# A change to a kernel

A Trainium2 kernel in Tile. Each change is traced through the code before it is run; then its result is given, and at the end why.

## The inputs

From the reference program:

~~~python
D_MODEL = 1024
BATCH = 1
SEQ = 1024
DEPTH = 1
DEC_BATCH = 8
DEC_SEQ = 8
PAST_LEN = 4096
PAGE_SIZE = 128
N_HEADS = 8
N_KV_HEADS = 2
HEAD_DIM = 64
GQA_GROUP = N_HEADS // N_KV_HEADS
WINDOW = 128
ATTN_WIDTH = N_HEADS * HEAD_DIM
KV_WIDTH = N_KV_HEADS * HEAD_DIM
SCALE = HEAD_DIM ** -0.5
HG_HEADS = 4
HG_DK = 128
HG_DV = 128
HG_KEY_WIDTH = HG_HEADS * HG_DK
HG_WIDTH = HG_HEADS * HG_DV
HG_CHUNK = 64
MIX_WIDTH = ATTN_WIDTH + HG_WIDTH
IN_SPLITS = [ATTN_WIDTH, KV_WIDTH, KV_WIDTH, HG_KEY_WIDTH, HG_KEY_WIDTH, HG_WIDTH, HG_WIDTH]
IN_WIDTH = sum(IN_SPLITS)
D_FF = 2816
EPS = 1e-6
kernel_name = "hymba_swa_sink_hgrn2_macaron_step"
_drawn_inputs = setup_inputs
def setup_inputs(seed: int = 0) -> dict:
    key = jax.random.key(seed)
    ks = jax.random.split(key, 24)
    f32 = jnp.float32
    win_buf = min(WINDOW, PAST_LEN)
    def nrm(k, shape, scale):
        return jax.random.normal(k, shape, f32) * scale
    def gain(k, shape):
        return 1.0 + 0.02 * jax.random.normal(k, shape, f32)
    return {
        "x_prompt": nrm(ks[0], (BATCH, SEQ, D_MODEL), 1.0),
        "x_sample": nrm(ks[1], (DEC_BATCH, DEC_SEQ, D_MODEL), 1.0),
        "cache_k_win": nrm(ks[2], (DEPTH, DEC_BATCH, win_buf, N_KV_HEADS, HEAD_DIM), 1.0),
        "cache_v_win": nrm(ks[3], (DEPTH, DEC_BATCH, win_buf, N_KV_HEADS, HEAD_DIM), 1.0),
        "state_hgrn": nrm(ks[4], (DEPTH, DEC_BATCH, HG_HEADS, HG_DK, HG_DV), 0.5),
        "w_in": nrm(ks[5], (DEPTH, D_MODEL, IN_WIDTH), D_MODEL ** -0.5),
        "b_in": nrm(ks[6], (DEPTH, IN_WIDTH), 0.02),
        "attn_sinks": nrm(ks[7], (DEPTH, N_HEADS), 0.5),
        "attn_out_norm": gain(ks[8], (DEPTH, ATTN_WIDTH)),
        "hg_lb_logits": nrm(ks[9], (DEPTH + 1, HG_KEY_WIDTH), 0.1),
        "hg_out_norm": gain(ks[10], (DEPTH, HG_DV)),
        "w_out": nrm(ks[11], (DEPTH, MIX_WIDTH, D_MODEL), MIX_WIDTH ** -0.5),
        "ffn1_w_gu": nrm(ks[12], (DEPTH, D_MODEL, 2 * D_FF), D_MODEL ** -0.5),
        "ffn1_w_down": nrm(ks[13], (DEPTH, D_FF, D_MODEL), D_FF ** -0.5),
        "ffn2_w_gu": nrm(ks[14], (DEPTH, D_MODEL, 2 * D_FF), D_MODEL ** -0.5),
        "ffn2_w_down": nrm(ks[15], (DEPTH, D_FF, D_MODEL), D_FF ** -0.5),
        "norm_ffn1_pre": gain(ks[16], (DEPTH, D_MODEL)),
        "norm_ffn1_post": gain(ks[17], (DEPTH, D_MODEL)),
        "norm_mix_pre": gain(ks[18], (DEPTH, D_MODEL)),
        "norm_mix_post": gain(ks[19], (DEPTH, D_MODEL)),
        "norm_ffn2_pre": gain(ks[20], (DEPTH, D_MODEL)),
        "norm_ffn2_post": gain(ks[21], (DEPTH, D_MODEL)),
    }
def setup_inputs(seed=0):
    import zlib
    import numpy as np
    out = dict(_drawn_inputs(seed))
    spreads = {}
    factors = {'attn_sinks': 8.0,
     'attn_out_norm': 18.904,
     'hg_out_norm': 26.673,
     'norm_ffn1_pre': 3.224,
     'norm_ffn1_post': 4.64,
     'norm_mix_post': 11.33,
     'norm_ffn2_pre': 20.51,
     'norm_ffn2_post': 34.126}
    for name, (base, spread) in spreads.items():
        noise = np.random.default_rng([zlib.crc32(name.encode()), seed]).standard_normal(out[name].shape)
        drawn = base * np.exp(spread * noise) if base else spread * noise
        out[name] = __import__('jax').numpy.asarray(drawn.astype(out[name].dtype))
    for name, factor in factors.items():
        out[name] = (out[name] * factor).astype(out[name].dtype)
    return out
~~~

## The kernel

This version passes the check below. Parts that the changes do not touch are left out, as marked.

~~~python
from contextlib import ExitStack, nullcontext
import concourse.bass as bass
import concourse.tile as tile
from concourse import mybir
from concourse._compat import with_exitstack
from concourse.masks import make_identity
F32 = mybir.dt.float32
F32R = mybir.dt.float32r
I32 = mybir.dt.int32
U8 = mybir.dt.uint8
BF16 = mybir.dt.bfloat16
AF = mybir.ActivationFunctionType
# ... lines 13 to 15 left out
P = 128
D = 1024
# ... lines 18 to 34 left out
NRAW = 3
# ... lines 36 to 40 left out
def tile_step(ctx: ExitStack, tc: tile.TileContext, A: dict, O: list):
    nc = tc.nc
    V, S, G, PE = nc.vector, nc.scalar, nc.gpsimd, nc.tensor
    cp = ctx.enter_context(tc.tile_pool(name="cp", bufs=1))
    pp = ctx.enter_context(tc.tile_pool(name="pp", bufs=1))
    ps = ctx.enter_context(tc.tile_pool(name="ps", bufs=1, space=PSUM))
    dr = ctx.enter_context(tc.tile_pool(name="dr", bufs=1, space=DRAM))
    cnt = [0]
    def uid(s):
        cnt[0] += 1
        return f"{s}_{cnt[0]}"
    def mmbank(s="mm"):
        return ps.tile([P, 512], F32, tag="mm", bufs=4, name=uid(s))
    def axbank(s="ax"):
        return ps.tile([P, 512], F32, tag="ax", bufs=4, name=uid(s))
    def hslot(n):
        w = WIDTH[n]
        return pp.tile([P, 4, w], F32R, tag=f"h{w}", bufs=8 if w == 384 else 4, name=uid("h"))
    def big(dt=F32, shape=(P, 4, 384)):
        return pp.tile(list(shape), dt, tag="big", bufs=12, name=uid("big"))
    class Ahead:
        def __init__(self, loads, n=2):
            self.loads, self.ready, self.n = list(loads), [], n
        def fill(self, n=None):
            while self.loads and len(self.ready) < (self.n if n is None else n):
                self.ready.append(self.loads.pop(0)())
# ... lines 67 to 71 left out
    def rawslot(shape=(P, KC, P)):
        return pp.tile(list(shape), F32, tag="raw", bufs=NRAW, name=uid("raw"))
# ... lines 74 to 76 left out
    def tick():
        for name in list(streams):
# ... lines 79 to 85 left out
    def need(name):
        st = streams.pop(name, None)
        if st is not None:
            for _ in st[0]:
# ... lines 90 to 117 left out
    def mix_consts():
# ... lines 119 to 123 left out
        G.affine_select(band, band, pattern=[[1, 256]], compare_op=ALU.is_ge, fill=NEG,
                        base=0, channel_multiplier=-1)
        G.affine_select(band, band, pattern=[[-1, 256]], compare_op=ALU.is_ge, fill=NEG,
# ... lines 127 to 131 left out
        tmp = pp.tile([P, 8, P], I32, tag="big", bufs=12, name="mtmp")
        tf = pp.tile([P, 8, P], F32, tag="big", bufs=12, name="mtmpf")
        col, row, x = tmp[:, 0], tmp[:, 1], tmp[:, 2]
        G.iota(col, pattern=[[1, P]], base=0, channel_multiplier=0)
        G.iota(row, pattern=[[0, P]], base=0, channel_multiplier=1)
# ... lines 137 to 143 left out
        for i, h in enumerate(LEVELS[2:]):
# ... lines 145 to 152 left out
        tm2 = pp.tile([P, 4, 136], I32, tag="big", bufs=12, name="mtmp2")
        tf2 = pp.tile([P, 4, 136], F32, tag="big", bufs=12, name="mtmpf2")
        G.iota(tm2[:, 0], pattern=[[1, 136]], base=0, channel_multiplier=0)
        V.tensor_copy(tf2[:, 0], tm2[:, 0])
        G.iota(tm2[:, 1, 0:1], pattern=[[0, 1]], base=0, channel_multiplier=1)
# ... lines 158 to 174 left out
    def rsqrt(y, x, wk):
        t, q = wk
        def square():
            if y.shape[-1] == 1:
# ... lines 179 to 188 left out
    def root(y, x):
        G.tensor_tensor(y, x, mhalf[:y.shape[0], :y.shape[-1]], op=ALU.pow)
    def small():
        return pp.tile([P, 4, 8], F32, tag="small", bufs=10, name=uid("sm"))
    made = {}
    def split(hi, lo, src, lo_eng=None):
        made['S'] = S.copy(hi, src).ins
        (lo_eng or V).tensor_tensor(lo, src, hi.bitcast(F32), op=ALU.subtract)
    def load_w(src, pool, tag, bufs, shape=(P, KC, P)):
        raw = rawslot(shape)
        nc.sync.dma_start(raw, src)
        hi = pool.tile(list(shape), F32R, tag=tag, bufs=bufs, name=uid(tag + "h"))
        lo = pool.tile(list(shape), F32R, tag=tag, bufs=bufs, name=uid(tag + "l"))
        split(hi, lo, raw)
# ... lines 203 to 205 left out
    def load_up(w, c0):
        return load_w(wsrc(w, c0), pp, "wsp", 8)
    def mm3(out, a, b, first, last, resume=False):
        PE.matmul(out, a[0], b[0], start=first, stop=False, skip_group_check=resume)
        PE.matmul(out, a[0], b[1], start=False, stop=False, skip_group_check=resume)
        return PE.matmul(out, a[1], b[0], start=False, stop=last, skip_group_check=resume).ins
# ... lines 212 to 216 left out
    def proj_tok(banks, wt, h, n, ks):
        for i, bank in enumerate(banks):
            r = rows_of(n, i)
            for k2, k in enumerate(ks):
# ... lines 221 to 227 left out
    def tmp2(name, shape=(P, 512)):
        return pp.tile(list(shape), F32, tag="t2", bufs=8, name=uid(name))
    def mean_root(ss, dst=None):
        w = ss.shape[-1]
# ... lines 232 to 234 left out
        made = PE.matmul(x, omean, ss, start=True, stop=True)
# ... lines 236 to 238 left out
        V.tensor_tensor(t, x, t, op=ALU.mult)
        V.scalar_tensor_tensor(y, t, -3.0 * RS ** 2, y, op0=ALU.add, op1=ALU.mult)
        S.activation(t, y, AF.Square)
        V.tensor_tensor(t, x, t, op=ALU.mult)
# ... lines 243 to 250 left out
    def bcast_steps(part, w, out, add=None):
        ss = tmp2("ss")
        for d in range(KC):
# ... lines 254 to 258 left out
            sum_squares(G if add else V, ss[:, :w], sq[:, :w], d)
# ... lines 260 to 268 left out
        out.append(rb)
        yield
    def post_t(y, xsrc, gpost, xdst=None):
# ... lines 272 to 276 left out
        for d in range(KC):
# ... lines 278 to 281 left out
            G.tensor_tensor(part(d), part(d), xt[:, :w], op=ALU.add)
# ... lines 283 to 287 left out
    def pre_t(y, gpre, h):
# ... lines 289 to 294 left out
        for d in range(KC):
# ... lines 296 to 299 left out
            split(hi, lo, t[:, :w], G)
# ... lines 301 to 333 left out
    def post_n(n, y, sm, xsrc, xdst=None):
        def load(i):
            t = [tmp2("xt") for _ in range(2)]
# ... lines 337 to 352 left out
    def pre_n(n, y, gpre, h, dst):
# ... lines 354 to 371 left out
        for d in range(KC):
            bank = axbank("tr")
            for i in range(3):
                r = rows_of(n, i)
                PE.transpose(bank[:, i * P:i * P + r], y[d // 4][:r, i, (d % 4) * P:(d % 4) * P + P],
# ... lines 377 to 388 left out
        V.tensor_tensor(lo, src, hi.bitcast(F32), op=ALU.subtract)
# ... lines 390 to 404 left out
    def pre_s(n, y, gpre, part, SF, dst=None):
# ... lines 406 to 417 left out
        for kh in range(2):
            a = big()
            part[n].append(a)
            for k in range(4):
                bank = axbank("tr")
                for i in range(3):
                    PE.transpose(bank[:, i * P:(i + 1) * P], y[kh][:, i, k * P:(k + 1) * P], ident)
# ... lines 425 to 437 left out
        V.tensor_tensor(s1, a21, a22, op=ALU.add)
        yield
        V.tensor_tensor(s2, s1, a11, op=ALU.subtract)
        yield from factor(SF, 6, s2)
        V.tensor_tensor(a21, a11, a21, op=ALU.subtract)
        yield from factor(SF, 5, s1)
        V.tensor_tensor(a12, a12, s2, op=ALU.subtract)
# ... lines 445 to 453 left out
        for hf in range(2):
# ... lines 455 to 458 left out
    def load_first(ws):
        w = WIDTH[0]
        x = [big(F32, (P, 4, w)), big(F32, (P, 4, w))]
        raws = [big(F32, (P, KC, P)) for _ in ws]
# ... lines 463 to 480 left out
    def pre_first(x, gpre, h, raws, wts):
        w = WIDTH[0]
        spare = axbank()
        for _ in range(WARM):
            warm = PE.matmul(spare[:, :P], ones, ones, start=True, stop=True).ins
        tiles = [None] * len(raws)
        h[0] = new_h(0)
        last = {"PE": warm}
# ... lines 489 to 495 left out
        def weight(n, k, m, e="V"):
            if k == 0:
                tiles[n] = [pp.tile([P, KC, P], F32R, tag="wsp", bufs=8, name=uid("w")) for _ in range(2)]
# ... lines 499 to 502 left out
            with after(e):
                order(e, (V if e == "V" else G).tensor_tensor(lo[:, ks], raw[:, ks], hi[:, ks].bitcast(F32),
# ... lines 505 to 511 left out
                order("V", V.scalar_tensor_tensor(lo, x_part(d), g, hi.bitcast(F32), op0=ALU.mult, op1=ALU.subtract))
        def products(bank, n, ks):
            for k in ks:
                with after("PE"):
                    last["PE"] = mm3(bank[:, :w], (tiles[n][0][:, k, :], tiles[n][1][:, k, :]), hcol(h[0], k, w),
# ... lines 517 to 527 left out
        for k in (0, 4):
# ... lines 529 to 533 left out
            weight(1, k, 4, "G" if k else "V")
# ... lines 535 to 550 left out
        with after("PE"), after("V"), after("S"):
            made = mean_root(ss, rb)
        order("PE", made[0])
# ... lines 554 to 566 left out
    def make_ffn(wgu, wdn, h, tag):
# ... lines 568 to 616 left out
        def factor(u, m):
# ... lines 618 to 626 left out
            if m == 6:
                comb("t1", b12, b11)
                src = comb("t2", b22, sm_["t1"])
            elif m == 7:
                src = comb("t3", b22, b12)
            elif m == 4:
                src = comb("t4", b21, sm_["t2"])
            else:
                src = {1: b11, 2: b21, 3: b22, 5: sm_.get("t1"), 8: b12}[m]
            if m in (1, 2, 3, 8):
                w = pp.tile([P, 2, 512], F32R, tag="wsp", bufs=8, name=uid("w"))
            else:
                w = f.pool.tile([P, 2, 512], F32R, tag="wf", bufs=4, name=uid("w"))
            split(w[:, 0], w[:, 1], src)
# ... lines 641 to 687 left out
        def right_load(u):
            k = f.units[u - 1][0]
            t1, t2_ = [big(F32, (P, 3, 512)) for _ in range(2)]
# ... lines 691 to 705 left out
        def in_place(m, k, t):
            if m in halves:
                hi = pp.tile([P, 512], F32R, tag="t2", bufs=8, name=uid("fh"))
                split(hi, t.bitcast(F32R), t)
# ... lines 710 to 725 left out
        def begin(units):
# ... lines 727 to 735 left out
            for i, (kind, u, m) in enumerate(st):
                if kind == "p" and m in (1, 2, 6, 5, 7):
                    f.todo.append((i, u, m))
# ... lines 739 to 742 left out
        def prepare(i):
            while f.todo and f.todo[0][0] <= i + AHEAD:
                _, u, m = f.todo.pop(0)
                factor(u, m)
        def up(hooks={}):
            for i, (kind, u, m) in enumerate(f.steps):
# ... lines 749 to 767 left out
        def begin_down():
            W[0] = Ahead([lambda k=k, hf=hf: load_w(wdn[k * 256:(k + 1) * 256, hf * 512:hf * 512 + 512].rearrange(
                "(k p) m -> p k m", p=P), pp, "wsp", 8, (P, 2, 512)) for hf in range(2) for k in range(NK)])
            def act(k):
                t = kept_tile(k).rearrange("p (k l) w -> p k l w", k=2)[:, :, :, :WIDTH[0]]
                raw = f.pool.tile([P, 2, WIDTH[0]], F32, tag="wf", bufs=4, name=uid("ar"))
                nc.sync.dma_start(raw, acts[:, 2 * k:2 * k + 2])
                split(t[:, :, 1], t[:, :, 0], raw)
# ... lines 776 to 779 left out
        def down(last=None):
# ... lines 781 to 785 left out
            for hf in range(2):
                banks = [mmbank() for _ in range(4)]
                for kp in range(NK):
                    wt = W[0].next()
                    if hf == 0:
                        kept.append(AC[0].next())
# ... lines 792 to 794 left out
                    for i, bank in enumerate(banks):
# ... lines 796 to 806 left out
        def begin_pair(ms, inner):
            def weight(m, ks):
                n, k0 = len(ks), ks[0]
                if m in halves:
                    hi, lo = [pp.tile([P, 2, 512], F32R, tag="wsp", bufs=8, name=uid("w")) for _ in range(2)]
# ... lines 812 to 821 left out
                hi, lo = [pp.tile([P, 2, 512], F32R, tag="wsp", bufs=8, name=uid("w")) for _ in range(2)]
                split(hi[:, :n], lo[:, :n], raw[:, :n])
                return hi, lo
            def act(m, ks):
                n, k0 = len(ks), ks[0]
                t = hslot(1).rearrange("p (k l) w -> p k l w", k=2)
                if inner:
                    raw = f.pool.tile([P, 2, 384], F32, tag="wf", bufs=4, name=uid("ar"))
                else:
                    raw = pp.tile([P, 2, 384], F32, tag="h384", bufs=8, name=uid("ar"))
                nc.sync.dma_start(raw[:, :n], FA[:, k0:k0 + n, SLOT[m]])
                split(t[:, :n, 1], t[:, :n, 0], raw[:, :n])
# ... lines 834 to 838 left out
        def put(m, i, bank):
# ... lines 840 to 844 left out
            elif m == 6:
                V.tensor_tensor(y1[1][:, i], bank, y1[0][:, i], op=ALU.add)
                G.tensor_copy(y2[0][:, i], y1[1][:, i])
# ... lines 848 to 854 left out
            elif m == 7:
                add(y2[0])
                G.tensor_tensor(y2[1][:, i], y2[1][:, i], y2[0][:, i], op=ALU.add)
            else:
                add(y2[0])
        def pair(ms, inner=True, each=None, last=None, late=1):
            if ms not in W:
                begin_pair(ms, inner)
            for m in ms:
                if m in (1, 6, 5):
                    for n in {1: (1,), 6: (1, 2), 5: (2,)}[m]:
                        f.ys.setdefault(n, []).append(big(F32, (P, 3, 512)))
                banks = [mmbank() for _ in range(3)]
                cut = len(GROUPS) - (late if m == ms[-1] else 1)
                for gs in [GROUPS[g:g + 1] for g in range(cut)] + [GROUPS[cut:]]:
# ... lines 870 to 873 left out
                    for i, bank in enumerate(banks):
                        ts = slice(i * P, (i + 1) * P)
                        for g, ks in enumerate(gs):
                            if i == 0:
                                ops.append((W[ms].next(), AC[ms].next()))
                            wt, a = ops[g]
                            for k2, k in enumerate(ks):
# ... lines 881 to 888 left out
                    for _ in gs:
# ... lines 890 to 901 left out
    def mixing(tp, h):
        w_in, w_out = A["w_in"], A["w_out"][0]
        def t2(shape=(P, 512)):
            return tmp2("t2", shape)
# ... lines 906 to 910 left out
        of = tmp2("own", (P, 4, 32))
        G.memset(of, 1.0)
        G.affine_select(of, of, pattern=[[-8, 4], [1, 32]], compare_op=ALU.is_ge, fill=0.0, base=0,
                        channel_multiplier=0)
        G.affine_select(of, of, pattern=[[8, 4], [-1, 32]], compare_op=ALU.is_ge, fill=0.0, base=7,
                        channel_multiplier=0)
        G.tensor_copy(own, of)
        Z, KX, VN, MT, M = {}, {}, {}, {}, {}
# ... lines 919 to 923 left out
        def w_in_units(n):
# ... lines 925 to 935 left out
            kx = KX[n] = tp.tile([P, 512], F32, tag="kx", bufs=2, name=uid("kx"))
            vn = VN[n] = tp.tile([P, 4, P], F32, tag="vn", bufs=2, name=uid("vn"))
            if n == 0:
                G.memset(kx[:, 64:P], 0.0)
            else:
                q0 = P * NPB[n - 1]
                G.tensor_copy(kx[:, :P], KX[n - 1][:, q0:q0 + P])
                G.tensor_copy(vn[:, 0], VN[n - 1][:, NPB[n - 1]])
            tr(Z_K, kx[:, P:P + w])
            vt = t2()
# ... lines 946 to 950 left out
            for i in range(nb):
                r = rows_of(n, i)
                PE.transpose(bank[:r, i * P:(i + 1) * P], vt[:, i * P:i * P + r], ident)
# ... lines 954 to 973 left out
            banks = [mmbank() for _ in range(nb)]
            if n == 0:
                both_parts = []
                for kh in range(2):
                    t = pp.tile([P, 4, 2, NS], F32R, tag="t2", bufs=8, name=uid("hs"))
                    for l in range(2):
                        S.copy(t[:, :, l], h[0][l][kh][:, :, 256:320])
                    both_parts.append(t)
            for kk in range(4):
                wt = load_w(A["w_val"][kk].rearrange("p (k m) -> p k m", k=2), pp, "wsp", 8, (P, 2, 512))
                proj_tok(banks[:NPB[n]], wt, h[n], n, (2 * kk, 2 * kk + 1))
                if n == 0:
                    for k2 in range(2):
                        k = 2 * kk + k2
                        st = both_parts[k // 4][:, k % 4].rearrange("p l t -> p (l t)")
                        for l in range(2):
                            PE.matmul(banks[2], st, wt[l][:, k2], start=k == 0 and l == 0, stop=k == KC - 1 and l == 1)
# ... lines 991 to 994 left out
            if n == 0:
                t = t2()
                S.copy(t[:NS], banks[2][NS:])
                G.tensor_tensor(t[:NS], t[:NS], bhi[:NS], op=ALU.add)
# ... lines 999 to 1010 left out
        def finish_attn(n, o, r, sl):
# ... lines 1012 to 1020 left out
            for c in range(4):
                PE.transpose(b4[:, c, :r], o[:r, c * P:(c + 1) * P], ident[:r, :r])
            put_mix(n, 0, sl, b4[:, :, :r])
            yield
        def attn_block(n, b):
# ... lines 1026 to 1028 left out
            of_ = t2()
# ... lines 1030 to 1037 left out
            for pr in range(2):
                pt, banks = [], [axbank("sc")[:, :384].rearrange("p (i c) -> p i c", i=2) for _ in range(2)]
                for i in range(2):
                    for hq in halves:
                        k0 = b * P + 64 * hq
                        for g in range(2):
                            PE.matmul(banks[g][rows(hq), i, cs],
                                      zq[rows(g), 2 * pr + i, b * P + 64 * hq:b * P + 64 * hq + 64],
                                      kx[rows(g), k0 + cs.start:k0 + cs.stop], start=True, stop=True)
                for g in range(2):
                    pt.append(t2())
                    p = pt[g][:, 64:448].rearrange("p (i c) -> p i c", i=2)
                    G.memset(pt[g][rows(0), 448:], 0.0)
                    G.memset(pt[g][rows(1), :64], 0.0)
# ... lines 1052 to 1068 left out
                pT, tb2 = [], [axbank("pT").rearrange("p (g i s q) -> p g i s q", g=2, i=2, s=2) for _ in range(2)]
                for i in range(2):
                    for g in range(2):
                        for slot, at in ((0, (0, 64)), (1, (128, -64))):
                            for hq in halves:
                                if not first or slot != hq:
                                    c = 64 + 192 * i + at[hq]
                                    PE.transpose(tb2[hq][:, g, i, slot], pt[g][rows(hq), c:c + P],
                                                 ident[rows(hq), rows(hq)])
                for hq in halves:
                    t = t2((P, 2, 2, 2, 64))
                    ss = slice(1 - hq, 2 - hq) if first else slice(0, 2)
                    (S.copy if hq else V.tensor_copy)(t[:, :, :, ss], tb2[hq][:, :, :, ss])
                    pT.append(t)
                yield
                ob = [axbank("pv")[:, :256].rearrange("p (i h q) -> p i h q", i=2, h=2) for _ in range(2)]
                for turn in TURNS:
                    for g in range(2):
                        for par, (hq, blk) in enumerate(turn):
                            if (hq, blk) in pieces:
                                alone = (hq, blk) in ((0, 1), (1, 1))
                                PE.matmul(ob[par][rows(g), :, hq], vn[rows(par), b + (blk + hq) // 2, rows(g)],
# ... lines 1091 to 1105 left out
            tb = axbank("pvT")
            for m in range(4):
                PE.transpose(tb[:, m * P:(m + 1) * P], of_[:, m * P:(m + 1) * P], ident)
            o = t2()
            V.tensor_tensor(o.rearrange("p (g m d) -> p m g d", g=2, m=4),
                            tb.rearrange("p (m g d) -> p m g d", m=4, g=2),
                            mx[:, 3].rearrange("p (g m) -> p m g", g=2).unsqueeze(3).to_broadcast([P, 4, 2, 64]),
                            op=ALU.mult)
            yield from finish_attn(n, o, P, slice(b * P, (b + 1) * P))
        def intra(n, res):
            z, w, pw = Z[n], WIDTH[n], NPB[n] * P
            K, Q, f = [z[i] for i in ("k", "hq", "f")]
            pool_d = big()
            D = pool_d.rearrange("p a t -> p (a t)")
            At = big(F32, (P, 3, 4, P))
            G.memset(At, 0.0)
            C = tp.tile([P, 3, 4, 32], F32, tag="cm", bufs=1, name=uid("cm"))
            Ds, off = [f[:, :, :w]], 0
            for h in (1, 2, 4, 8, 16, 32, 64):
                nx = (w if h <= 4 else pw) // (2 * h)
                Dv = Ds[-1][:, :, :2 * nx].rearrange("p a (x e) -> p a x e", e=2)
                Ds.append(D[:, off:off + 4 * nx].rearrange("p (a x) -> p a x", a=4))
                G.tensor_tensor(Ds[-1], Dv[:, :, :, 0], Dv[:, :, :, 1], op=ALU.mult)
                off += 4 * nx
            def parts(h):
                return [(P, slice(0, 3))] if n else [(P, slice(0, 2))] + ([(NS, slice(2, 3))] if h <= 4 else [])
            def blocks(s, h):
                b5 = axbank(s)[:, :384].rearrange("p (b a t) -> p b a t", b=3, a=4)
                for r, bs in parts(h):
                    for b in range(bs.start, bs.stop):
                        for a in range(4):
                            for i in range(r // 32):
                                cs = slice(b * P + 32 * i, b * P + 32 * i + 32)
                                PE.matmul(b5[32 * i:32 * i + 32, b, a], K[:, a, cs], Q[:, a, cs],
# ... lines 1140 to 1142 left out
            for r, bs in parts(1):
                V.tensor_tensor(C[:r, bs], b5[:r, bs], ident32[:r].unsqueeze(1).unsqueeze(1).to_broadcast(
                    [r, bs.stop - bs.start, 4, 32]), op=ALU.mult)
            V.tensor_tensor(Q[:, :, :w], Q[:, :, :w], f[:, :, :w], op=ALU.mult)
            yield
            for h in reversed(LEVELS):
                if h <= 16:
                    b5 = blocks("lv", h)
                    for r, bs in parts(h):
                        nb = 4 * (bs.stop - bs.start)
                        V.copy_predicated(C[:r, bs].rearrange("p b a t -> p (b a) t"),
                                          lmask[h][:r].unsqueeze(1).to_broadcast([r, nb, 32]),
                                          b5[:r, bs].rearrange("p b a t -> p (b a) t"))
                        if (r, h) in ((NS, 4), (P, 16)):
                            for i in range(r // 32):
                                ds = slice(32 * i, 32 * i + 32)
                                G.tensor_copy(At[ds, bs, :, ds], C[ds, bs])
                elif h == 64:
                    b4 = axbank("l64")[:, :NPB[n] * 128].rearrange("p (b a t) -> p b a t", b=NPB[n], a=2)
                    for b in range(NPB[n]):
                        for a in range(4):
                            hf = slice(64 * (a % 2), 64 * (a % 2) + 64)
                            PE.matmul(b4[hf, b, a // 2], K[:, a, b * P:b * P + 64], Q[:, a, b * P + 64:b * P + P],
# ... lines 1166 to 1168 left out
                else:
                    per = 3
                    for b0 in range(0, NPB[n], per):
                        bs = range(b0, min(b0 + per, NPB[n]))
                        b4 = axbank(f"l{h}")[:, :per * 4 * h].rearrange("p (b a t) -> p b a t", b=per, a=4)
                        for b in bs:
                            for a in range(4):
                                for c in range(0, P, 2 * h):
                                    t = b * P + c
                                    PE.matmul(b4[c:c + h, b - b0, a], K[:, a, t:t + h],
                                              Q[:, a, t + h:t + 2 * h], start=True, stop=True)
# ... lines 1180 to 1183 left out
                Qv, Kv = [t[:, :, :cols].rearrange("p a (x u) -> p a x u", u=2 * h) for t in (Q, K)]
                Dv = Ds.pop(0)[:, :, :2 * nx].rearrange("p a (x e) -> p a x e", e=2)
                V.tensor_tensor(Qv[:, :, :, h:], Qv[:, :, :, h:], Dv[:, :, :, 0:1].to_broadcast([P, 4, nx, h]),
                                op=ALU.mult)
                for xs in [slice(0, 1), slice(1, nx)] if h == 64 else [slice(0, nx)]:
                    G.tensor_tensor(Kv[:, :, xs, :h], Kv[:, :, xs, :h],
                                    Dv[:, :, xs, 1:2].to_broadcast([P, 4, xs.stop - xs.start, h]), op=ALU.mult)
# ... lines 1191 to 1193 left out
            res.update(At=At, Q=Q, K=K, D=Ds[0], D8=Ds8)
        def finish_hgrn(n, bank, r, c0):
            sm = small()
            o = t2((P, 4, P))
# ... lines 1198 to 1202 left out
            V.tensor_tensor(o[:r], b4[:r], sm[:r, 1, :4].unsqueeze(2).to_broadcast([r, 4, P]), op=ALU.mult)
# ... lines 1204 to 1206 left out
            tb = axbank("hT").rearrange("p (a t) -> p a t", a=4)
            for a in range(4):
                PE.transpose(tb[:, a, :r], o[:r, a], ident[:r, :r])
            m = t2((P, 4, P))
            V.tensor_tensor(m[:, :, :r], tb[:, :, :r], Z[n]["g"][:, :, c0:c0 + r], op=ALU.mult)
            put_mix(n, 1, slice(c0, c0 + r), m[:, :, :r])
            yield
        def finish_samples(n, bank, r, c0):
            sm = small()
            o = t2((P, 2, P))
# ... lines 1217 to 1221 left out
            V.tensor_tensor(o, b2, sm[:, 1, :2].unsqueeze(2).to_broadcast([P, 2, P]), op=ALU.mult)
# ... lines 1223 to 1225 left out
            tb = axbank("hT")[:, :256].rearrange("p (f t) -> p f t", f=2)
            for f in range(2):
                PE.transpose(tb[:, f], o[:, f], ident)
            m = t2((P, 4, r))
            V.tensor_tensor(m, tb.rearrange("p f (e t) -> p (f e) t", e=2), Z[n]["g"][:, :, c0:c0 + r], op=ALU.mult)
            put_mix(n, 1, slice(c0, c0 + r), m)
            yield
        def hgrn_block(n, b):
# ... lines 1234 to 1239 left out
            At, Q, K, D = [M[n][i] for i in ("At", "Q", "K", "D")]
            cs = slice(c0, c0 + P)
            tb = axbank("kT").rearrange("p (a t) -> p a t", a=4)
            for a in range(4):
                PE.transpose(tb[:, a], K[:, a, cs], ident)
            kn = t2((P, 4, P))
            S.copy(kn, tb)
# ... lines 1247 to 1250 left out
            for a in range(4):
                PE.matmul(ob[:, a * P:(a + 1) * P], At[:, b, a], z["v"][:, b, a * P:(a + 1) * P],
                          start=True, stop=first)
                if not first:
                    PE.matmul(ob[:, a * P:(a + 1) * P], Q[:, a, cs], st[:, a], start=False, stop=True)
            yield
            ub = axbank("u").rearrange("p (a t) -> p a t", a=4)
            for a in range(4):
                PE.matmul(ub[:, a], kn[:, a], z["v"][:, b, a * P:(a + 1) * P], start=True, stop=True)
            if first:
                V.tensor_copy(st, ub)
            else:
                for a in range(4):
                    V.scalar_tensor_tensor(st[:, a], st[:, a], D[:, a, b:b + 1], ub[:, a],
                                           op0=ALU.mult, op1=ALU.add)
            yield from finish_hgrn(n, ob, P, c0)
        def sample_attn():
            n = 0
            zq, kx, vn = Z[n]["q"], KX[n], VN[n]
            def cached(src, hb):
                t = tmp2("kv", (P, 4, P))
                nc.sync.dma_start(t, A[src][0, 4 * hb:4 * hb + 4].rearrange("b w g d -> w b (g d)"))
                return t
            vsc = dr.tile([NS, P], F32, name="vsc")
            nc.sync.dma_start(vsc, vn[:NS, 3])
            vnew = tmp2("vnew", (P, 512))
            vnew2 = tmp2("vnew", (P, 512))
            vnb = [vnew, vnew2]
            for hb in range(2):
                nc.sync.dma_start(vnb[hb][:8].rearrange("j (b c) -> j b c", b=4),
                                  vsc[32 * hb:32 * hb + 32].rearrange("(b j) c -> j b c", b=4))
            keys = big(F32, (P, 8, 136))
            nc.sync.dma_start(keys[:, :, :P], A["cache_kT"].rearrange("p (b t) -> p b t", b=8))
            V.tensor_copy(keys[:, :, P:], kx[:, P + 256:P + 320].rearrange("p (b t) -> p b t", b=8))
            qs = t2((P, 8, 4, 8))
            V.tensor_copy(qs.rearrange("p b m t -> p m b t"),
                          zq[:, :, 256:320].rearrange("p m (b t) -> p m b t", b=8))
            yield
            osc = dr.tile([4, P, 64], F32, name="osc")
            for hb in range(2):
                vc = cached("cache_v_win", hb)
                for g in range(2):
                    bank = axbank("ssc")
                    for i in range(4):
                        PE.matmul(bank[32 * i:32 * i + 32, :136],
                                  qs[64 * g:64 * g + 64, 4 * hb + i].rearrange("p m t -> p (m t)"),
                                  keys[64 * g:64 * g + 64, 4 * hb + i], start=True, stop=True)
                    p = t2((P, 136))
                    sm = small()
                    V.tensor_tensor_reduce(out=p, in0=bank[:, :136], in1=smask, op0=ALU.add, op1=ALU.max,
                                           scale=1.0, scalar=NEG, accum_out=sm[:, 0, 0:1])
                    snk = ssink[:, g:g + 1]
                    V.scalar_tensor_tensor(sm[:, 0, 1:2], sm[:, 0, 0:1], 0.125, snk, op0=ALU.mult, op1=ALU.max)
                    V.tensor_tensor(sm[:, 0, 2:3], snk, sm[:, 0, 1:2], op=ALU.subtract)
                    V.tensor_scalar(sm[:, 0, 3:4], sm[:, 0, 1:2], -1.0, None, op0=ALU.mult)
                    S.activation(sm[:, 0, 2:3], sm[:, 0, 2:3], AF.Exp)
                    S.activation(p, p, AF.Exp, bias=sm[:, 0, 3:4], scale=0.125, accum_out=sm[:, 1, 0:1])
                    V.tensor_tensor(sm[:, 1, 1:2], sm[:, 1, 0:1], sm[:, 0, 2:3], op=ALU.add)
                    V.reciprocal(sm[:, 1, 2:3], sm[:, 1, 1:2])
                    yield
                    bank = axbank("spT")
                    PE.transpose(bank[:, :P], p[:, :P], ident)
                    PE.transpose(bank[:8, P:2 * P], p[:, P:136], ident)
                    pT = t2((P, 2, P))
                    V.tensor_copy(pT[:, 0], bank[:, :P])
                    V.tensor_copy(pT[:8, 1], bank[:8, P:2 * P])
                    yield
                    ob = axbank("spv")
                    for i in range(4):
                        PE.matmul(ob[32 * i:32 * i + 32, :64], pT[:, 0, 32 * i:32 * i + 32],
                                  vc[:, i, g * 64:g * 64 + 64], start=True, stop=False, skip_group_check=True)
                    for i in range(4):
                        c = i * P + g * 64
                        PE.matmul(ob[32 * i:32 * i + 32, :64], pT[:8, 1, 32 * i:32 * i + 32],
                                  vnb[hb][:8, c:c + 64], start=False, stop=True, skip_group_check=True)
                    o = t2((P, 64))
                    V.tensor_scalar(o, ob[:, :64], sm[:, 1, 2:3], None, op0=ALU.mult)
                    nc.sync.dma_start(osc[2 * g + hb], o)
                    yield
            o = t2()
            for b in range(8):
                for g in range(2):
                    nc.sync.dma_start(
                        o[8 * b:8 * b + 8, 256 * g:256 * g + 256].rearrange("t (m d) -> t m d", m=4),
                        osc[2 * g + b // 4, 32 * (b % 4):32 * (b % 4) + 32].rearrange("(m t) d -> t m d", m=4))
            yield
            yield from finish_attn(n, o, NS, slice(256, 320))
        def sample_hgrn():
            n, c0, r = 0, 256, NS
# ... lines 1340 to 1368 stand in the diff
                    a = 2 * f + e
                    for hf in range(2):
                        PE.matmul(of[sr[2 * e + hf]], At[:r, a, sr[hf]], z["v"][:r, 2, a * P:(a + 1) * P],
                                  start=True, stop=False, skip_group_check=True)
                for b in range(4):
                    for e in range(2):
                        for hf in range(2):
                            PE.matmul(of[sr[2 * e + hf]], qms[e][:, hf, b], sts[e][:, 4 * hf + b], start=False,
                                      stop=b == 3, skip_group_check=True)
                for e in range(2):
                    G.tensor_tensor(sts[e], sts[e], D[:, 2 * f + e].unsqueeze(2).to_broadcast([P, 8, P]), op=ALU.mult)
                yield
                for hf in range(2):
# ... lines 1382 to 1389 stand in the diff
                        yield
                for e in range(2):
                    nc.sync.dma_start(O[7][0][:, 2 * f + e].rearrange("b k v -> k b v"), sts[e])
                yield
            yield from finish_samples(n, ob, r, c0)
        def kv_out(n):
            kx, vn = KX[n], VN[n]
            if n == 0:
                nc.sync.dma_start(O[8], kx[:, P + 256:P + 256 + NS])
                nc.sync.dma_start(O[9], vn[:NS, 3])
            else:
                nc.sync.dma_start(O[2], kx[:, P + 256:P + 256 + P])
                nc.sync.dma_start(O[3], vn[:, 3])
            yield
        def both(*gens):
            gens = list(gens)
            while gens:
                for g_ in list(gens):
                    if next(g_, "end") == "end":
                        gens.remove(g_)
                    else:
                        yield
        def chain(*gens):
            for g_ in gens:
                yield from g_
        def mixer(n):
            MT[n] = new_h(n)
            at = [attn_block(n, b) for b in range(NPB[n])]
            M[n] = {}
            hg = [intra(n, M[n])] + [hgrn_block(n, b) for b in range(NPB[n])]
            if n == 0:
                at = at + [sample_attn(), kv_out(0)]
                hg = hg + [sample_hgrn()]
            if n == 2:
                at.append(kv_out(2))
            yield from both(chain(*hg), chain(*at))
            if n == 2:
                nc.sync.dma_start(O[4][0, 0].rearrange("h k v -> k h v"), state[0])
        def w_out_units(n, ys, sums):
            w = WIDTH[n]
            if n == 0:
                y = ys[n] = [big(), big()]
                for d in range(KC):
                    wt = load_w(w_out[:, d * P:(d + 1) * P].rearrange("(k p) m -> p k m", p=P), pp, "wsp", 8)
                    bank = mmbank()
                    proj(bank[:, :w], wt, MT[n], w, range(4))
                    tick()
                    proj(bank[:, :w], wt, MT[n], w, range(4, 8))
                    S.copy(y[d // 4][:, d % 4, :w], bank[:, :w])
                    tick()
                return
            y = ys[n] = [big(F32, (P, 3, 512)), big(F32, (P, 3, 512))]
            sm = sums[n] = small()
            wts = Ahead([lambda kk=kk, hf=hf: load_w(w_out[
                kk * 256:(kk + 1) * 256, hf * 512:hf * 512 + 512].rearrange("(k p) m -> p k m", p=P),
                pp, "wsp", 8, (P, 2, 512)) for hf in range(2) for kk in range(4)])
            for hf in range(2):
                banks = [mmbank() for _ in range(3)]
                for kk in range(4):
                    wt = wts.next()
                    proj_tok(banks, wt, MT[n], n, (2 * kk, 2 * kk + 1))
                    tick()
                    tick()
                g = gain_row(A["norm_mix_post"], None, hf)
                for i in range(3):
                    S.activation(junk, banks[i], AF.Square, scale=D ** -0.5,
                                 accum_out=sm[:, 0, 4 * hf + i:4 * hf + i + 1])
                    S.copy(y[hf][:, i], banks[i])
                for i in range(3):
                    V.tensor_tensor(y[hf][:, i], y[hf][:, i], g, op=ALU.mult)
        return w_in_units, mixer, w_out_units
    def seq(*gens):
        for g_ in gens:
            yield from g_
    RM = [0.88, 1.08, 1.24]
    RA0, RA1, RB0, RB1 = 1.2, 0.75, 0.6, 0.8
    HEAD1, HEAD2 = 9, (4, 13, 22)
    PA, PB, PC = (1, 6, 2), (5, 3), (7, 4)
    def units(k0):
        return [(k + h * NK, k >= k0) for k in [*range(k0, NK), *range(k0)] for h in range(2)]
# ... lines 1470 to 1501 left out
    with tc.tile_pool(name="f1", bufs=1) as tp:
        f1.pool = tp
        for j in first[3:]:
            stored = f1.up0(j, w0)
            if j in XAT:
                with tc.issue_after(stored):
                    xs.append(load_x(len(xs)))
# ... lines 1509 to 1530 left out
    with tc.tile_pool(name="mx", bufs=1) as tp:
# ... lines 1532 to 1565 left out
    def ready_half():
# ... lines 1567 to 1569 left out
        xr = tail["x"] = [big(F32, (P, 3, 512)) for _ in range(2)]
        for hf in range(2):
# ... lines 1572 to 1576 left out
        for i in range(3):
            G.tensor_tensor(y[:, i], y[:, i], gb[1], op=ALU.mult)
# ... lines 1579 to 1592 left out
        for hf, src in ((0, yg), (1, y[1][:, i])):
            V.scalar_tensor_tensor(src, src, sm[:, 1, 0:1], tail["x"][hf][:, i], op0=ALU.mult, op1=ALU.add)
            (nc.scalar if hf else nc.sync).dma_start(O[0][t0:t0 + P, hf * 512:hf * 512 + 512], src)
    with tc.tile_pool(name="f2", bufs=1) as tp:
# ... lines 1597 to 1613 left out
def _laid_out(inputs):
# ... lines 1615 to 1624 left out
    paired = np.array(heads + list(range(512, 2816)))
# ... lines 1626 to 1649 left out
def kernel(**inputs):
# ... lines 1651 to 1655 left out
    for name, a in _laid_out(inputs).items():
        arrays[f"in_{name}_dram"] = a
        A[name] = nc.dram_tensor(f"in_{name}_dram", a.shape, mybir.dt.from_np(a.dtype), kind="ExternalInput").ap()
    for i, shape in enumerate(_OUTS):
        O.append(nc.dram_tensor(f"out_{i}_dram", shape, F32, kind="ExternalOutput").ap())
# ... lines 1661 to 1664 left out
~~~

## The check

Each version is built for the chip and then run in the instruction-level simulator with its race detector on. The run must end, and the outputs must be finite and agree with the reference within bounds. A version can fail by a data race, a semaphore race, a deadlock, NaN or inf, wrong values, a read of memory that it has not written, or a refusal by the build. The simulator fills memory that was never written with NaN and refuses most reads of bytes that still belong to an earlier tile. Tile gives a tile its slot at its first write; tiles of one tag take their slots in the order in which the code first writes them, while other ready work may be reordered; a deadlock over slots is found when the kernel is built. The race detector takes semaphore waits and drains, with what follows from them, as order. Queue order serves between TensorE's matmuls and transposes, except in the row-tile case below; on another engine it does not order a compute instruction's write after an earlier compute instruction's read, whatever the distance. It also counts as data races, when nothing orders them, two engines on one PSUM bank and 32-partition quadrant, reads included; two matmuls from different row tiles of one tiling mode into one bank and quadrant; and two Pool instructions in which different Q7 cores both read or both write the same 16 partitions, the cores being counted from each operand's start partition. A wait on an engine's compute instruction covers its earlier compute instructions. Most reads of SBUF or PSUM bytes last written under another tensor's name are refused, padding included.

## Change 1, to the kernel above

~~~diff
--- before.py
+++ after.py
@@ -1340,29 +1340,34 @@
             z = Z[n]
             At, Q, K, D = [M[n][i] for i in ("At", "Q", "K", "D8")]
             At, Q, K, D = At[:, 2], Q[:, :, c0:c0 + r], K[:, :, c0:c0 + r], D[:, :, c0 // 8:(c0 + r) // 8]
+            def parts(shape):
+                return [pp.tile(list(shape), F32R, tag="t2", bufs=8, name=uid("sp")) for _ in range(2)]
             ks = t2((P, 4, r))
             S.copy(ks, K)
             tb = axbank("skT")[:, :256].rearrange("p (f t) -> p f t", f=2)
             for f in range(2):
                 PE.transpose(tb[:, f], ks[:, 2 * f:2 * f + 2].rearrange("p e t -> p (e t)"), ident)
-            kn = t2((P, 2, P))
-            V.tensor_copy(kn, tb)
+            kt = pp.tile([P, 2, 2, P], F32R, tag="t2", bufs=8, name=uid("sp"))
+            kn = kt[:, 0], kt[:, 1]
+            split(*kn, tb)
             ob = axbank("sav")
             sr = [slice(32 * hf, 32 * hf + 32) for hf in range(4)]
             for f in range(2):
-                sts, qms = [], []
+                sts = []
+                qm2 = t2((P, 2, 2, 4, 32))
+                qms = [qm2[:, e] for e in range(2)]
                 for a in (2 * f, 2 * f + 1):
                     st = big(F32, (P, 8, P))
                     nc.sync.dma_start(st, A["state_hgrn"][0][:, a].rearrange("b k v -> k b v"))
-                    qm = t2((P, 2, 4, 32))
-                    G.tensor_tensor(qm, Q[:, a].rearrange("p (f t) -> p f t", f=2).unsqueeze(2).to_broadcast(
+                    G.tensor_tensor(qms[a % 2], Q[:, a].rearrange("p (f t) -> p f t", f=2).unsqueeze(2).to_broadcast(
                         [P, 2, 4, 32]), own.unsqueeze(1).to_broadcast([P, 2, 4, 32]), op=ALU.mult)
                     sts.append(st)
-                    qms.append(qm)
                 vb = t2((P, 4, P))
                 for rs, c in ((slice(0, NS), 256 * f), (slice(NS, P), P * f)):
                     V.tensor_tensor(vb[rs], z["v"][rs, 2, c:c + P].unsqueeze(1).to_broadcast([NS, 4, P]),
                                     seqm[rs].unsqueeze(2).to_broadcast([NS, 4, P]), op=ALU.mult)
+                vr = parts((P, 4, P))
+                split(*vr, vb)
                 yield
                 of = ob[:, f * P:(f + 1) * P]
                 for e in range(2):
@@ -1382,8 +1387,11 @@
                     ubs = []
                     for e in range(2):
                         ub = axbank("su").rearrange("p (b t) -> p b t", b=4)
-                        PE.matmul(ub, kn[sr[2 * e + hf], f], vb[sr[2 * e + hf]], start=True, stop=True)
                         ubs.append((ub, sts[e][:, 4 * hf:4 * hf + 4]))
+                    for i, (x, v) in enumerate(((0, 0), (0, 1), (1, 0))):
+                        for e in range(2):
+                            rs = sr[2 * e + hf]
+                            PE.matmul(ubs[e][0], kn[x][rs, f], vr[v][rs], start=i == 0, stop=i == 2)
                     for ub, sl in ubs:
                         V.tensor_tensor(sl, sl, ub, op=ALU.add)
                     if hf == 0:
~~~

### Trace

**Step 1. The diff, hunk by hunk.**
- A local `parts(shape)` returns two F32R tiles of tag "t2" (bufs 8).
- `kn`, formerly one F32 tile, becomes `kt` [P,2,2,P] F32R, tag "t2". Its halves are `kn[0]` and `kn[1]`, filled by `split(*kn, tb)` from the PSUM bank "skT".
- The two `qm` tiles become one "t2" tile `qm2` (P,2,2,4,32), with `qms[e]` as views. The G write goes to `qms[a % 2]`.
- `vb` stays, and `vr = parts((P, 4, P))` with `split(*vr, vb)` adds two "t2" tiles per `f`.
- The one fp32 matmul per `e` into a "su" bank becomes three F32R matmuls, interleaved over `e`.

**Step 2. Shapes and bytes.** `kt` has 2·2·128 = 512 elements, 2048 bytes. `qm2` has 2·2·4·32 = 512, also 2048, and each `vr` tile has 4·128 = 512. The tag already holds (P,512) F32 tiles, so its slot size and the SBUF total do not grow.

**Step 3. `split(*kn, tb)`.** `S.copy(hi, src)` reads PSUM on ScalarE and writes F32R to SBUF. Then `tensor_tensor(lo, src, hi.bitcast(F32), op=ALU.subtract)` runs on VectorE. Can the two engines collide on the bank? The subtract reads `hi`, which the copy writes, so a semaphore separates them. VectorE has one PSUM input (`tb`) and one SBUF input (`hi`); the PSUM page allows at most one tensor input from PSUM. `tb` is [128,2,128] and `kt[:, 0]` is [128,2,128]. The two transposes f = 0, 1 fill all 256 columns on 128 partitions, so nothing unwritten is read. `kt` is filled whole under its own name.

**Step 4. `qm2` indices.** For f = 0, a is 0, 1 and `a % 2` gives 0, 1. For f = 1, a is 2, 3 and gives 0, 1 again. `qms[a % 2]` is [P,2,4,32], as the old `qm` was. The readers use `qms[e][:, hf, b]`, 32 columns, with a = 2f + e, so each half meets its own `sts[e]`. Both Pool writes start at partition 0, so each Q7 core keeps its own partitions, and the two writes hit disjoint bytes.

**Step 5. `split(*vr, vb)`.** `vb` is written on rows 0:64 and 64:128 before it, so all 128 partitions are written. ScalarE copies and VectorE subtracts, both SBUF inputs starting at partition 0. That is one quadrant, so the held-instruction hang condition does not arise.

**Step 6. The products.** For hf = 0: (x,v) = (0,0) with start, then (0,1), then (1,0) with stop. Within each, e = 0 uses rows 0:32 into `ubs[0]` and e = 1 uses rows 64:96 into `ubs[1]`. For hf = 1 the rows are 32:64 and 96:128. The stationary operand is `kn[x][rs, f]` [32,128]; the moving one is `vr[v][rs]` [32,4,128], N = 512, exactly one bank.

Do different row tiles meet in one bank? Each "su" tile receives one row tile only, and e = 0 and e = 1 have separate tiles, so separate banks. Does the interleaving break accumulation? The PSUM page says a start clears bits over one bank and the quadrants written. The groups are in two banks, so neither clears the other. The sum is hi·hi + hi·lo + lo·hi, which omits only lo·lo, as `mm3` does. The values hold.

Operand types: both are F32R and were written as F32R. The Trainium skill does not say that a float32r matmul with 32 rows is refused. It does say that such matmuls force col_grp, and the output already covers 128 columns.

**Step 7. "ax" banks.** `ob` stays live, two "su" banks are live, and the interleaved `sample_attn` holds one bank per segment: 4 of 4. First writes go `ubs[0]`, `ubs[1]`, the order of the calls. Each bank's matmuls need no later "ax" tile of another generator. The adds then free both before the yield. No cycle arises.

**Step 8. "t2" slots: is there a cycle over eight?** While `f` is being set up, `sample_hgrn` holds `kt`, `qm2`, `vb`, `vr[0]` and needs `vr[1]`: five. Before, it held `kn`, two `qm` and `vb`: four. `ks` is done after its transposes.

`sample_attn` holds `vnew`, `vnew2`, `qs` after its first segment. In the `hb` loop it adds `vc` and one of `p`, `pT`, `o`. The yields of `both` decide the pairing, and some stand in left-out lines. The worst pairing is taken: `sample_attn` with `vnew`, `vnew2`, `qs`, `vc` and a transient. Code order then counts 5 + 5 = 10 against 8, so release must come from ready work.

**Step 9. Which of those ten can go without `vr[1]`?**
- `p` ends with two transposes into "spT"; these need an "ax" bank and no "t2" tile. "skT" is free after the `kt` split, and `ob` can be written by the At and qms matmuls, so "spT" gets a bank.
- `pT` ends with matmuls into "spv", likewise without "t2".
- `o` ends with its DMA to `osc`.
- `qm2` ends with the `qms` matmuls, which need `ob`, `sts` and `At`, and neither `vr` nor `vb`. They stand after the yield, but ready work may be reordered.

What cannot go is `kt`, `vb`, `vr[0]`, `vr[1]` (the lo write frees `vb`) and `vnew`, `vnew2`, `qs`, `vc`, whose later readers wait for later "t2" tiles. That is eight of eight, so the lo write finds a slot. Then `vb` goes and the queue moves on.

**Step 10. Second trip, f = 1.** The "su" matmuls of f = 0 come earlier in the code and need no new "t2" tile, so the old `vr` pair is free. Only `kt` remains, and the count is again eight at most. Once `sample_attn` has made `pT` for g = 1 of hb = 0, `vnew` and the first `vc` can go too, so later pairings are looser. `finish_samples` needs `o` and `m` after `kt` and `vr` have no more readers than the matmuls already written.

Other generators that `tick` advances may hold "t2" tiles as well. `vt`, a tile of `w_in_units`, ends in transposes without another "t2" tile. Left-out lines could hold more; that stays open.

**Step 11. Neighbours.** The adds `V.tensor_tensor(sl, sl, ub, op=ALU.add)` read the bank after its last matmul, one PSUM input each. They follow the Pool scaling of `sts[e]`, a tracked dependency. `made['S']` is rewritten by every `split`, here as anywhere.

**Step 12. Weighing.** No certain fault was found. The riskiest new access is the first write of `vr[1]` in the "t2" queue. It is closed by the release of `qm2` through `PE.matmul(of[sr[2 * e + hf]], qms[e][:, hf, b], ...)`, which leaves eight unavoidable tiles for eight slots. The margin is zero, so a deadlock at build is the main alternative, with a refusal of 32-row F32R matmuls far behind. The forecast is a pass.

Verdict before the run: it passes the check (chance of passing: 73 in 100).

### Result

The version passed the check. It also gave the right result on a Trainium2 chip.

## Why change 1 passed

A near version deadlocked:

~~~text
DeadlockException: Deadlock detected!
Tile t2_1325_9027 (needed by I-9029, InstCustomDveAnt from kernel.py::1300) is waiting for a slot of tag 't2' of pool 'pp' (bufs=8); all of that tag's slots are held by kv_1323_9020, sp_1266_8682, sp_1267_8683, sp_1314_8955, sp_1315_8956, t2_1308_8929, vnew_1305_8922, vnew_1306_8923.
Tile big_1455_9841 (needed by I-9842, InstMemset from kernel.py::1121) is waiting for a slot of tag 'big' of pool 'pp' (bufs=12); all of that tag's slots are held by big_1012_7034, big_1038_7183, big_1282_8778, big_1307_8926, big_1309_8944, big_1311_8948, big_1327_9037, big_1365_9291, big_1366_9298, big_1399_9500, big_1426_9675, big_859_6081.
[cut]
~~~

From that version to this one:

~~~diff
--- before.py
+++ after.py
@@ -1348,18 +1348,19 @@
             for f in range(2):
                 PE.transpose(tb[:, f], ks[:, 2 * f:2 * f + 2].rearrange("p e t -> p (e t)"), ident)
-            kn = parts((P, 2, P))
+            kt = pp.tile([P, 2, 2, P], F32R, tag="t2", bufs=8, name=uid("sp"))
+            kn = kt[:, 0], kt[:, 1]
             split(*kn, tb)
             ob = axbank("sav")
             sr = [slice(32 * hf, 32 * hf + 32) for hf in range(4)]
             for f in range(2):
-                sts, qms = [], []
+                sts = []
+                qm2 = t2((P, 2, 2, 4, 32))
+                qms = [qm2[:, e] for e in range(2)]
                 for a in (2 * f, 2 * f + 1):
                     st = big(F32, (P, 8, P))
                     nc.sync.dma_start(st, A["state_hgrn"][0][:, a].rearrange("b k v -> k b v"))
-                    qm = t2((P, 2, 4, 32))
-                    G.tensor_tensor(qm, Q[:, a].rearrange("p (f t) -> p f t", f=2).unsqueeze(2).to_broadcast(
+                    G.tensor_tensor(qms[a % 2], Q[:, a].rearrange("p (f t) -> p f t", f=2).unsqueeze(2).to_broadcast(
                         [P, 2, 4, 32]), own.unsqueeze(1).to_broadcast([P, 2, 4, 32]), op=ALU.mult)
                     sts.append(st)
-                    qms.append(qm)
                 vb = t2((P, 4, P))
                 for rs, c in ((slice(0, NS), 256 * f), (slice(NS, P), P * f)):
~~~

The place most likely to break was the eight "t2" slots of pool "pp". The near version deadlocked there: `p` (t2_1325, needed by the `tensor_tensor_reduce`) found all eight held. By creation order these are both `kn` tiles (sp_1266, sp_1267), both `vr` tiles of f = 1 (sp_1314, sp_1315), `vnew` and `vnew2`, `qs` (t2_1308) and `vc` (kv_1323). The four attention tiles cannot go before `p` is written, because the later steps of `sample_attn` read them. `kn` and `vr` wait for the "su" matmuls. By the turns of `both`, the first "su" banks of f = 1 come after "spT" in code order, and "spT" needs `p`; the cut message does not print that link.

`kt = pp.tile([P, 2, 2, P], F32R, tag="t2", ...)` puts both `kn` halves, 2 × 1024 bytes, into one 2048-byte tile. Seven stay held and `p` gets the eighth slot. `pT` then takes the slot `p` leaves after its transposes, and `o` the one `pT` leaves.

`qm2` likewise makes two slots one, but no `qm` tile is among the near version's holders. The packing of `kn` is thus the line the message ties to; `kt` without `qm2` is not run.

The rule, first write takes a slot and tiles of one tag follow code order, comes from the stated check.

The arithmetic is sound: three products per "su" bank, `start=i == 0`, one row tile and one accumulation group per bank.

The trace in hindsight. The forecast was right, and steps 8 to 10 looked at the right tag, but at the wrong tile. Step 9 is false in counting `vc` beside the first `vr[1]`: "That is eight of eight, so the lo write finds a slot". In the near version no yield stands between `kn` (1266, 1267) and the first `vr` pair, so counting the `uid` calls makes that pair 1274 and 1275, before `vnew` (1305): no tile of `sample_attn` stands beside it. The pair 1314, 1315 belongs to f = 1 and comes before `vc` (1323), so first-write order keeps `vc` out there too. Without `qm2`, seven remain at that second pair: `kt`, `vb`, two `vr`, `vnew`, `vnew2`, `qs`. Step 12 repeats it with "the first write of `vr[1]`"; the tight write is `p` in the second trip, eighth after seven. The pass settles the doubt over a build deadlock and over 32-row F32R matmuls being refused. Steps 8 and 10 rested on pairings partly in left-out lines.

To carry over. When a change splits operands into hi and lo tiles in a shared tag, list the tiles that stay live in every interleaved generator and check that the next first write in code order still has a slot; packing two halves into one tile can be the slot that decides it.
